# A change to a kernel

A Trainium2 kernel in raw Bass. Each change is traced through the code before it is run; then its result is given, and at the end why.

## The inputs

From the reference program:

~~~python
D_MODEL = 1024
BATCH = 1
SEQ = 512
DEPTH = 1
PLE_DIM = 256
HEAD_DIM = 64
D_CONF = 3 * D_MODEL // 8
D_SHORT = 3 * D_MODEL // 8
D_POOL = D_MODEL - D_CONF - D_SHORT
D_IN = 2 * D_CONF + 3 * D_SHORT + D_POOL
IN_SPLITS = tuple(int(v) for v in np.cumsum([D_CONF, D_CONF, D_SHORT, D_SHORT, D_SHORT]))
CONF_KERNEL = 31
SHORT_KERNEL = 3
POOL_WINDOWS = (2, 4, 8, 16)
N_POOL_GROUPS = len(POOL_WINDOWS)
POOL_GROUP = D_POOL // N_POOL_GROUPS
N_EXPERTS = 32
TOP_K = 4
D_EXPERT = D_MODEL
SWIGLU_LIMIT = 7.0
SWIGLU_ALPHA = 1.702
MOE_BLOCK = 128
LN_EPS = 1e-5
DEEPNORM_ALPHA = float((2 * DEPTH) ** 0.25)
DEEPNORM_BETA = float((8 * DEPTH) ** -0.25)
ATTN_WIDTH = D_MODEL // 2
ATTN_HEADS = 8
ATTN_HEAD_DIM = ATTN_WIDTH // ATTN_HEADS
DILATED_PAIRS = ((128, 1), (512, 4), (2048, 16))
ATTN_BLOCK = 128
ROPE_THETA = 10000.0
HGRN_WIDTH = D_MODEL - ATTN_WIDTH
HGRN_EXPAND = 128
HGRN_HEADS = HGRN_WIDTH // HGRN_EXPAND
HGRN_CHUNK = 16
NORM_EPS = 1e-6
def setup_inputs(seed=0):
    out = dict(first_inputs(seed))
    for name, value in second_inputs(seed + 1).items():
        if name != "x":
            out[name + "_2"] = value
    return out
def setup_inputs(seed=0):
    import zlib
    import numpy as np
    out = dict(_drawn_inputs(seed))
    spreads = {}
    factors = {'conv_a_b': 2.698,
     'ln_a_b': 3.908,
     'router_b': 2.71,
     'b_gate_up': 7.932,
     'b_down': 5.238,
     'norm1_w_2': 4.296,
     'hgrn_norm_w_2': 6.846,
     'norm2_w_2': 13.47,
     'final_norm_w_2': 7.444}
    for name, (base, spread) in spreads.items():
        noise = np.random.default_rng([zlib.crc32(name.encode()), seed]).standard_normal(out[name].shape)
        drawn = base * np.exp(spread * noise) if base else spread * noise
        out[name] = __import__('jax').numpy.asarray(drawn.astype(out[name].dtype))
    for name, factor in factors.items():
        out[name] = (out[name] * factor).astype(out[name].dtype)
    return out
~~~

## The kernel

This version passes the check below. Parts that the changes do not touch are left out, as marked.

~~~python
from contextlib import ExitStack
import numpy as np
import concourse.bass as bass
from concourse import mybir
ALU = mybir.AluOpType
ACT = mybir.ActivationFunctionType
AX = mybir.AxisListType
F32 = mybir.dt.float32
F32R = mybir.dt.float32r
I32 = mybir.dt.int32
U32 = mybir.dt.uint32
P = 128
S = 512
D = 1024
KT = D // P
TT = S // P
# ... lines 17 to 22 left out
E = 32
TOPK = 4
# ... lines 25 to 30 left out
CAP = 96
BLOCKS = (S * TOPK + E * (CAP - 1)) // CAP
TABLE = BLOCKS + 4
LEAST_BLOCKS = -(-S * TOPK // CAP)
MAX_PER_EXPERT = -(-S // CAP)
META = 64
NB_META = 57
META_T = META - 1
META_LAST = META - 2
CHUNKS = 2
ROUNDS = 3
GU_PIECES = 8
PIECES = 12
ORDER = [0, 1, 10, 11, 2, 3, 4, 5, 6, 7, 8, 9]
PLACE = [ORDER.index(i) for i in range(PIECES)]
# ... lines 46 to 66 left out
CH = 4096
# ... lines 68 to 99 left out
    def wait(self, but=0):
        self.eng.wait_ge(self.sem, self.base + self.n - but)
def build(nc, a):
    ctx = ExitStack()
    with ctx:
# ... lines 105 to 109 left out
        with ExitStack() as alias:
            ring_r = [alias.enter_context(nc.sbuf_tensor(f"ring_r{n}", [P, w], F32R)) for n, w in enumerate(parts)]
# ... lines 112 to 124 left out
        meta = sb("meta", [1, META], I32)
        small = sb("small", [P, 128])
        bank = [ctx.enter_context(nc.psum_tensor(f"bank{i}", [P, 512], F32)) for i in range(8)]
        def v(at, n):
            return room[:, at:at + n]
        def vr(at, n):
            return room_r[:, at:at + n]
        def ring_at(at, n, of=None):
# ... lines 133 to 136 left out
        def pcol(name, n=0):
            return par[:, PAR[name] + n:PAR[name] + n + 1]
        eps_ln, eps_rms = pcol("eps", 0), pcol("eps", 1)
        ident = cst[:, 0:P]
        ones = cst[:, P:2 * P]
        before = cst[:, 2 * P:3 * P]
        xT = v(0, KT * S).rearrange("p (k t) -> p k t", k=KT)
        x_hi = ring_at(5 * CH, KT * S, ring_r).rearrange("p (k t) -> p k t", k=KT)
        x_lo = ring_at(4 * CH, KT * S, ring_r).rearrange("p (k t) -> p k t", k=KT)
# ... lines 146 to 158 left out
        AV, AG, CG, BV, BG, PL = [0, 2, 4], [1, 3, 5], [6, 8, 10], [7, 9, 11], [14, 15, 16], [12, 13]
        mixT = [z[:, j, :] for j in AV + BG + PL]
        SPLIT = [0, 1, 2, 6, 7]
        mixT_hi = {k: vr(n * S, S) for n, k in enumerate(SPLIT)}
        mixT_lo = {k: vr(4096 + (AV + BG + PL)[k] * S, S) for k in SPLIT}
# ... lines 164 to 176 left out
        GT = vr(9216, S)
# ... lines 178 to 180 left out
        gmat = v(10880, TT * E).rearrange("p (i e) -> p i e", i=TT)
        pos = v(11008, TT * E).rearrange("p (i e) -> p i e", i=TT)
        logit = v(11136, TT * E).rearrange("p (i e) -> p i e", i=TT)
# ... lines 184 to 194 stand in the diff
        up_sb = v(5120, 512)
        sig_sb = v(5632, 512)
        act_sb = [v(6144, 512), v(6656, 512)]
        actT_hi = vr(2048, KT * P).rearrange("p (k s) -> p k s", k=KT)
        actT_lo = vr(3072, KT * P).rearrange("p (k s) -> p k s", k=KT)
# ... lines 200 to 202 left out
        w_hi = [vr(at, HW) for at in (20480, 22528, 14336, 9216)]
# ... lines 204 to 218 left out
        metaf = v(7168, META)
# ... lines 220 to 224 left out
        uT_hi = vr(0, KT * S).rearrange("p (k t) -> p k t", k=KT)
# ... lines 226 to 248 left out
        mixed_hi = [vr(15616, S), ring_at(3 * CH + 7 * S, S, ring_r), None, None] + [vr(8192 + k * S, S) for k in range(HG_HEADS)]
        hg_lo, hg_hi = (vr(at, HG_HEADS * S).rearrange("p (h t) -> p h t", h=HG_HEADS) for at in (0, 8192))
# ... lines 251 to 253 left out
        wo2_hi = [[vr(2048 + n * 1024, 2 * S), vr(4096 + n * 2048, 4 * S)] for n in range(2)]
        on = c2[:, 2 * S:6 * S].rearrange("p (j c) -> p j c", j=TT)
# ... lines 256 to 263 left out
        u2T_hi = vr(0, KT * S).rearrange("p (k t) -> p k t", k=KT)
        u2T_lo = vr(20480, KT * S).rearrange("p (k t) -> p k t", k=KT)
# ... lines 266 to 278 left out
        slot_dram = nc.dram_tensor("slot_rows", (TABLE * CAP, 4), U32).ap()
        names = """xT_in consts_in xtok_in start_in ln_rows_in late_in table_zeroed h_out scattered y_out z_ready z_evac
            pads_ready conv_ready sq_ready mean_ready var_ready std_ready ln_a_ready sgl_ready pool_in_ready
# ... lines 282 to 288 stand in the diff
            hmix_ready sc_ready sc_done e2_ready pn_ready pt_ready pt_evac pv_ready pv_evac o2_ready h3_ready
            u2T_hi u2T_lo f_ready fs_ready f_evac fhi_done flo_done kt_hi kt_lo fd_ready
            out_ready out_written pool_waited dve_steps pool_steps moe_dve lb_ready
# ... lines 292 to 307 left out
        def after(b, s):
            return b * PIECES + (s + 1)
# ... lines 310 to 324 left out
            q = 2 - n
            eng.wait_ge(chunk_in[q], 16 * (PRE_SLOT.count(q) + len(range(q, HALVES, RING2)) + 1))
            return slot(q).rearrange("p (k c) -> p k c", k=KT)
        def bdn_bank(g):
            return bank[3] if g == 6 else bank[5 * (g % 2)]
        def xt_bank(b, q):
            return bank[6 + q] if isinstance(b, int) and b == 0 else bank[q]
        def ffn_used(f):
            return 2 * f + 2 if f < FFN_T else 2 * FFN_T + (f - FFN_T) + 1
        block = ctx.enter_context(nc.Block())
        @block.sync
        def _(sp):
            x_rows = a["xT"].rearrange("p (k t) -> p k t", k=KT)
# ... lines 338 to 348 left out
                  .then_inc(chunk_in[PRE_SLOT[n]], 16)
            sp.wait_ge(s["meta_ready"], 3)
            T = sp.value_load(meta[0:1, META_T:META_T + 1], min_val=LEAST_BLOCKS, max_val=BLOCKS)
# ... lines 352 to 357 stand in the diff
                    elif i == 6:
                        sp.wait_ge(s["plep_ready"], 2 * TT)
                    elif i == 7:
                        sp.wait_ge(s["bdn_ready"], 2 * TT)
                    elif i == 8:
                        sp.wait_ge(s["pleg_ready"], 2 * TT)
                    sp.dma_start(raw_w[i], a["wmoe"][bass.ts(expert, 1), i].rearrange("o p n -> (o p) n"))\
# ... lines 365 to 367 left out
            sp.dma_start(rowvec[:, 0:D], a["rows"][2:3, :].broadcast_to([P, D])).then_inc(s["ln_rows_in"], 16)
            sp.dma_start(rowvec[:, D:2 * D], a["rows"][3:4, :].broadcast_to([P, D])).then_inc(s["ln_rows_in"], 16)
            def more_loads(b):
                with sp.If(b[0] < T):
# ... lines 372 to 374 left out
            with sp.Fori(1, BLOCKS, ROUNDS) as b:
                more_loads([b + q for q in range(ROUNDS)])
            for n in range(HALVES):
                if n < RING2:
                    sp.wait_ge(s["used"], last * PIECES + (PLACE[2 * n + 1] + 1))
# ... lines 380 to 382 left out
                if n == 1:
                    sp.wait_ge(s["y_out"], last * 16)
                    for i in range(TT):
                        sp.dma_start(acc[:, i, :], sum_dram[i * P:(i + 1) * P, :]).then_inc(sum_in[i], 16)
                if n == 2:
                    sp.wait_ge(s["used"], last * PIECES + (PLACE[7] + 1))
                    sp.dma_start(token_row[0:CAP, :], a["tokens"].broadcast_to([CAP, S])).then_inc(s["late_in"], 16)
# ... lines 390 to 394 left out
            for f in range(FFN_HALVES):
                if f == 0:
                    sp.wait_ge(s["vt_ready"], 8)
                elif f == 2:
                    sp.wait_ge(s["sc_done"], HEADS * TT)
                    sp.wait_ge(s["oT_ready"], TT)
                elif f >= FRAW:
                    sp.wait_ge(s["flo_done"], HALVES + WO_PARTS + f - FRAW + 1)
                sp.dma_start(fraw_w[f % FRAW], a["wf"][f]).then_inc(chunk_in[3 + f % FRAW], 16)
                if f == 2 * FRAW:
                    sp.wait_ge(s["o2_ready"], 2 * TT)
                    sp.dma_start(rowvec[:, 0:D], a["rows"][4:5, :].broadcast_to([P, D])).then_inc(s["ln_rows_in"], 16)
# ... lines 407 to 415 left out
        def _(pool):
            step = Steps(pool, s["pool_steps"])
# ... lines 418 to 424 left out
            for i in range(TT):
                pool.wait_ge(s["hn_ready"], TT)
                pool.tensor_tensor(acc[:, i, :], hn[:, i, :], rowvec[:, 0:D], ALU.mult).then_inc(s["h_ready"], 1)
                pool.wait_ge(s["h_ready"], 2 * i + 1)
# ... lines 429 to 439 stand in the diff
                for k in range(TOPK):
                    c = i * TOPK + k
                    pool.indirect_dma_start(slot_dram, bass.IndirectOffsetOnAxis(ap=dest[:, c:c + 1], axis=0),
# ... lines 443 to 448 left out
            T = pool.value_load(meta[0:1, META_T:META_T + 1], min_val=LEAST_BLOCKS, max_val=BLOCKS)
            def wait_counted(name, value):
                pool.wait_ge(s[name], value)
                pool.sem_inc(s["pool_waited"], 1)
            def gather(b):
                pool.tensor_copy(idx_tok[0:CAP, :], places[0:CAP, bass.ds(b, 1), 1]).then_inc(s["tok_kept"], 1)
                wait_counted("tok_kept", b + 1)
# ... lines 456 to 463 stand in the diff
            def rows_out(b):
                wait_counted("y_copied", b * 2 + 2)
                wait_counted("idx_kept", b * 2 + 2)
                pool.indirect_dma_start(sum_dram, bass.IndirectOffsetOnAxis(ap=idx_row[0:CAP, :], axis=0),
# ... lines 468 to 473 stand in the diff
                if not first:
# ... lines 475 to 488 stand in the diff
            pool.wait_ge(s["sum_begun"], 16 * TT)
            def more_pool(b):
                with pool.If(b[0] < T):
# ... lines 492 to 494 left out
            with pool.Fori(1, BLOCKS, ROUNDS) as b:
# ... lines 496 to 508 left out
        def _(act):
# ... lines 510 to 515 left out
            act.dma_start(rb[:, :], a["rb"].broadcast_to([P, E])).then_inc(s["consts_in"], 16)
            act.dma_start(eiota[:, :], a["eiota"].broadcast_to([P, E])).then_inc(s["consts_in"], 16)
            act.dma_start(pairs[:, :].bitcast(I32), a["pairs"]).then_inc(s["consts_in"], 16)
            act.dma_start(blockid[:, :], a["blockid"].broadcast_to([P, META])).then_inc(s["consts_in"], 16)
            def z_hi(c):
                chunk(act, c)
                act.activation(zw_hi[c], zw_raw[c], ACT.Copy).then_inc(s["zhi_done"], 1)
            act.wait_ge(s["xT_in"], 32)
            act.activation(x_hi[:, 0:KT // 2, :], xT[:, 0:KT // 2, :], ACT.Copy).then_inc(s["zhi_done"], 1)
            act.activation(x_hi[:, KT // 2:KT, :], xT[:, KT // 2:KT, :], ACT.Copy).then_inc(s["zhi_done"], 1)
            z_hi(1)
            for j in range(17):
# ... lines 528 to 531 left out
                act.activation(dst, bank[j % 4][:, :], ACT.Sigmoid if j in AG else ACT.Copy).then_inc(s["z_evac"], 1)
# ... lines 533 to 538 left out
            for rows in WO_ROWS:
                for n in range(2):
                    chunk(act, 5 + n)
                    act.activation(wo_hi[n][:, rows], wo_raw[n][:, rows], ACT.Copy).then_inc(s["zhi_done"], 1)
            def mix_hi(k):
                act.activation(mixT_hi[k], mixT[k], ACT.Copy).then_inc(s["zhi_done"], 1)
# ... lines 545 to 548 left out
            act.activation(rs_a, bank[5][:, :], ACT.Sqrt, bias=eps_ln, scale=1.0 / C_CONF).then_inc(s["std_ready"], 1)
            for i in range(2):
                act.wait_ge(s["pool_out_ready"], i + 1)
                act.activation(z[:, PL[i], :], bank[6 + i][:, :], ACT.Copy, scale=pcol("pool_scale", i))\
# ... lines 553 to 562 left out
            for i in range(TT):
                act.wait_ge(s["v1_ready"], i + 1)
                act.activation(rstd[:, i:i + 1], mva[:, i, 1:2], ACT.Sqrt, bias=eps_ln).then_inc(s["s1_ready"], 1)
# ... lines 566 to 568 left out
            for k in range(0, KT, 2):
                act.wait_ge(s["hnT_ready"], k + 1)
                act.activation(hT[:, k, :], bank[k][:, :], ACT.Identity, bias=pcol("ln1_b", k), scale=pcol("ln1_g", k))\
                   .then_inc(s["hT_done_a"], 1)
            act.wait_ge(s["router_ready"], 1)
            act.activation(lgT[0:E, :], bank[0][0:E, :], ACT.Copy).then_inc(s["lgT_ready"], 1)
            act.wait_ge(s["e_ready"], 1)
            act.activation(gate[:, :, :], gate[:, :, :], ACT.Exp).then_inc(s["e_ready"], 1)
            def split_hi(b, s_, first=False, end=None):
                landed(act, b, s_)
                if end is not None:
                    act.wait_ge(s["used"], after(end, PIECES + s_ - 4))
# ... lines 581 to 587 stand in the diff
                    act.wait_ge(s["used"], s_ - 3)
                elif s_ == 6:
                    act.wait_ge(s["plep_ready"], 2 * TT)
                elif s_ == 7:
                    act.wait_ge(s["bdn_ready"], 2 * TT)
                act.activation(w_hi[s_ % PAIRS], raw_w[ORDER[s_]], ACT.Copy)\
                   .then_inc(s["hi_done"], counted(first or end is not None, s_))
            def ple_gate(g):
# ... lines 596 to 600 left out
                act.activation(pproj[g % 4], bank[3 + g % 2][:, :], ACT.Copy).then_inc(s["ple_parts"], 1)
            act.wait_ge(s["h_ready"], 2 * TT)
            act.wait_ge(s["hnT_ready"], KT)
            def gathered_hi(b):
                act.wait_ge(s["xt_ready"], b + 1)
                for q in range(2):
                    ins = act.activation(xT_hi[:, 4 * q:4 * q + 4, 0:CAP],
                                         xt_bank(b, q)[:, 0:4 * CAP].rearrange("p (k s) -> p k s", k=4), ACT.Copy)
                ins.then_inc(s["x_hi"], 1)
            for g in range(2 * TT):
# ... lines 611 to 614 left out
                if g == 2 * TT - 2:
                    split_hi(0, 0, True)
                if g == 2:
                    act.wait_ge(s["gT_ready"], 1)
                    act.activation(GT, bank[6][:, :], ACT.Copy).then_inc(s["GT_ready"], 1)
# ... lines 620 to 628 stand in the diff
            def sigmoids(b, c):
                act.wait_ge(s["gate_done"], b * CHUNKS + (c + 1))
                act.activation(sig_sb[0:CAP, :], bank[2 * c][0:CAP, :], ACT.Sigmoid, scale=SW_ALPHA)\
                   .then_inc(s["sig_done"], 1)
            def turned_hi(b, c):
                act.wait_ge(s["turned"], b * CHUNKS + (c + 1))
# ... lines 635 to 640 stand in the diff
                for n in range(2):
                    act.activation(y_sb[0:CAP, n * 512:(n + 1) * 512], bank[6 + n][0:CAP, :], ACT.Copy,
                                   scale=gate_cur[0:CAP, :]).then_inc(s["y_copied"], 1)
            def first_chunk(b, first=False):
                sigmoids(b, 0)
                split_hi(b, 9, first)
                split_hi(b, 10, first)
# ... lines 648 to 654 stand in the diff
                half_in(act, h)
                act.activation(p_hi[h % RING2], p_raw[h % RING2], ACT.Copy).then_inc(s["fhi_done"], 1)
            def block_act(b):
                split_hi(b, 0)
# ... lines 659 to 667 stand in the diff
                first_chunk(b)
            def rest_act(b):
                sigmoids(last, 1)
                split_hi(b, 2, end=last)
                turned_hi(last, 1)
                split_hi(b, 3, end=last)
                half_hi(0)
                half_hi(1)
                outputs(last)
            def more_act(b):
                with act.If(b[0] < T):
# ... lines 679 to 681 left out
            with act.Fori(1, BLOCKS + 1, ROUNDS) as b:
                with act.If(b <= T):
                    more_act([b + q for q in range(ROUNDS)])
                    with act.If(T < b + ROUNDS):
                        rest_act(T)
            def deviation(i):
                act.wait_ge(s["v1_ready"], TT + i + 1)
                act.activation(rstd[:, i:i + 1], mva[:, i, 1:2], ACT.Sqrt, bias=eps_ln).then_inc(s["s2_ready"], 1)
            def mean_square(i):
# ... lines 691 to 693 left out
                act.activation(rstd[:, 4 + i:5 + i], rstd[:, 4 + i:5 + i], ACT.Sqrt, bias=eps_rms, scale=1.0 / D)\
                   .then_inc(s["ss_ready"], 1)
            def normed(i):
                act.wait_ge(s["x2_ready"], X2_ROOT[i])
                act.activation(un[:, i, :], h2[:, i, :], ACT.Copy, scale=rstd[:, 4 + i:5 + i]).then_inc(s["un_ready"], 1)
# ... lines 699 to 708 left out
            for k in range(KT):
                act.wait_ge(s["unT_ready"], k + 1)
                act.activation(uT_hi[:, k, :], bank[k][:, :], ACT.Copy, scale=pcol("norm1", k)).then_inc(s["uT_done_a"], 1)
# ... lines 712 to 714 left out
            for j in range(20):
# ... lines 716 to 722 left out
                else:
# ... lines 724 to 726 left out
                    act.activation(raw[:, m % 2, :], bank[j % 2][:, :], ACT.Copy).then_inc(s["p_evac"], 1)
# ... lines 728 to 739 left out
            def probs_out(u):
# ... lines 741 to 744 left out
                act.activation(pTa[i], bank[2 + u % 2][:, 0:(i + 1) * P], ACT.Copy).then_inc(s["pt_evac"], 1)
# ... lines 746 to 766 left out
            def wo_part_hi(q, n):
                out_rows(act, n)
                act.activation(wo2_hi[n][q], wo2_raw[n][:, wo_rows[q]], ACT.Copy).then_inc(s["fhi_done"], 1)
            def head_pair_hi(k):
                act.wait_ge(s["pv_evac"], 2 * k + 2)
                act.activation(mixed_hi[k], mixed[k], ACT.Copy).then_inc(s["fhi_done"], 1)
# ... lines 773 to 798 left out
            act.activation(hms, hms, ACT.Sqrt, bias=eps_rms, scale=1.0 / P).then_inc(s["ostd_ready"], 1)
# ... lines 800 to 804 left out
            for j in range(TT):
                act.wait_ge(s["hmix_ready"], j + 1)
                act.activation(hg_hi[:, :, j * P:(j + 1) * P], mix_hg[:, :, j * P:(j + 1) * P], ACT.Copy).then_inc(s["fhi_done"], 1)
            def ffn_hi(f):
# ... lines 809 to 813 left out
                act.activation(f_hi[f % FPAIRS], fraw_w[f % FRAW], ACT.Copy).then_inc(s["fhi_done"], 1)
            def tile_hi(k):
# ... lines 816 to 818 left out
                act.activation(kt_hi[:, k % 4, :], fact[:, k, :], ACT.Copy).then_inc(s["kt_hi"], 1)
# ... lines 820 to 826 left out
            for k in range(KT):
                act.wait_ge(s["unT_ready"], KT + k + 1)
                act.activation(u2T_hi[:, k, :], bank[k][:, :], ACT.Copy, scale=pcol("norm2", k)).then_inc(s["u2T_hi"], 1)
# ... lines 830 to 860 left out
        def _(pe):
# ... lines 862 to 872 left out
            def first_tile(j, ks):
                for k in ks:
                    ins = pe.matmul(bank[j][:, :], w0[:, j // 2, k, j % 2 * P:(j % 2 + 1) * P], xT[:, k, :], start=(k == 0), stop=(k == KT - 1),
                                    skip_group_check=True)
# ... lines 877 to 906 left out
            accumulate(bank[4][:, :], [(ones, z[:, t, :]) for t in AV]).then_inc(s["asum_ready"], 1)
# ... lines 908 to 913 left out
            accumulate(bank[5][:, :], [(ones, z[:, t, :]) for t in AG]).then_inc(s["var_ready"], 1)
# ... lines 915 to 948 left out
            for k in range(KT):
                hn_turn(TT - 1, k).then_inc(s["hnT_ready"], 1)
            for k in range(KT):
                pe.wait_ge(s["hT_done_v"] if k % 2 else s["hT_done_a"], k // 2 + 1)
                ins = pe.matmul(bank[0][0:E, :], rw[:, k, :], hT[:, k, :], start=(k == 0), stop=(k == KT - 1),
                                skip_group_check=True)
# ... lines 955 to 991 left out
            def gathered(b):
                pe.wait_ge(s["rows_in"], b * 16 + 16)
# ... lines 994 to 997 left out
            def bias_down(g):
                i, n = divmod(g, 2)
                if g >= 2:
                    pe.wait_ge(s["bdn_done"], g - 1)
# ... lines 1002 to 1011 left out
            for g in range(4, 2 * TT):
# ... lines 1013 to 1018 left out
                    gathered(0)
                bias_down(2 * g - 8)
                bias_down(2 * g - 7)
# ... lines 1022 to 1039 stand in the diff
                pe.wait_ge(s["lo_done"], after(b, s_))
                hi, lo = (w.rearrange("p (k h n) -> p k h n", k=2, h=2) for w in (w_hi[s_ % PAIRS], w_lo[i]))
                for q in range(2):
                    k = 2 * at + q
                    for h in range(2):
                        ins = product(bank[2 * c + h][:, :], xT_hi[:, k, :], xT_lo[:, k, :],
                                      hi[:, q, h, :], lo[:, q, h, :], False, k == KT - 1)
                        if k == KT - 1 and h == 0:
                            ins.then_inc(s["gate_done"], 1)
                ins.then_inc(s["used"], counted(first, s_))
            def down(b, s_, edge=False):
                i = ORDER[s_]
                d = i - GU_PIECES
                pe.wait_ge(s["lo_done"], after(b, s_))
                hi, lo = (w.rearrange("p (r c) -> p r c", r=2) for w in (w_hi[s_ % PAIRS], w_lo[i]))
# ... lines 1055 to 1060 left out
                ins.then_inc(s["used"], counted(edge, s_))
            def rest_of_down(b, last=False):
                pe.wait_ge(s["act_lo"], b * CHUNKS)
                down(b, 2, last)
# ... lines 1065 to 1072 stand in the diff
                    rest_of_down(b)
                gate_up(b, 4)
                gate_up(b, 5)
# ... lines 1076 to 1082 stand in the diff
                gate_up(b, 8)
                gate_up(b, 9)
                gathered(b + 1)
                if not first:
                    pe.wait_ge(s["y_copied"], b * 2)
                pe.wait_ge(s["act_lo"], b * CHUNKS + 1)
                down(b, 10)
                down(b, 11)
                turn(b, 1)
            block_pe(0, True)
            def sum_begun(i):
                pe.wait_ge(sum_in[i], 16)
                for n in range(2):
                    pe.matmul(bank[2 * i + n][:, :], ident, acc[:, i, n * 512:(n + 1) * 512], start=True, stop=False,
                              skip_group_check=True)
            def sum_ended(i):
                for n in range(2):
                    ins = pe.matmul(bank[2 * i + n][:, :], token_sel[0:CAP, i * P:(i + 1) * P],
                                    y_sb[0:CAP, n * 512:(n + 1) * 512], start=False, stop=True, skip_group_check=True)
# ... lines 1102 to 1111 left out
            def more_pe(b):
                with pe.If(b[0] < T):
                    block_pe(b[0], False)
                    if b[1:]:
                        more_pe(b[1:])
            with pe.Fori(1, BLOCKS + 1, ROUNDS) as b:
                with pe.If(b <= T):
                    more_pe([b + q for q in range(ROUNDS)])
                    with pe.If(T < b + ROUNDS):
# ... lines 1121 to 1127 stand in the diff
                for k in range(KT):
                    ins = pe.transpose(bank[k][:, i * P:(i + 1) * P], un[:, i, k * P:(k + 1) * P], ident)
                    if i == TT - 1:
                        ins.then_inc(s["unT_ready"], 1)
            def p_tile(j):
# ... lines 1133 to 1136 left out
                elif 6 <= j < 10:
                    pe.wait_ge(s["hsig_ready"], j - 1)
                elif 10 <= j < 14:
                    pe.wait_ge(s["p_evac_v"], j - 5)
                elif j >= 14:
# ... lines 1142 to 1337 left out
        def _(dve):
            step = Steps(dve, s["dve_steps"])
            def z_lo(c):
                dve.wait_ge(s["zhi_done"], 2 + c)
                dve.tensor_tensor(zw_lo[c], zw_raw[c], zw_hi[c].bitcast(F32), ALU.subtract).then_inc(s["zlo_done"], 1)
# ... lines 1343 to 1353 left out
            def conv(i):
# ... lines 1355 to 1365 left out
                dve.scalar_tensor_tensor(o[0], o[0], pcol("conv_a_b", i), o[1], ALU.add, ALU.add).then_inc(s["conv_ready"], 1)
# ... lines 1367 to 1388 left out
            for i in range(NC_T):
                dve.tensor_tensor(z[:, AV[i], :], z[:, AV[i], :], mu_a, ALU.subtract).then_inc(s["mean_ready"], 1)
            for i in range(2):
# ... lines 1392 to 1401 left out
                dve.tensor_tensor(dst, dst, src[:, POOL_PAD:PP], ALU.subtract).then_inc(s["pool_in_ready"], 1)
# ... lines 1403 to 1406 left out
            def mix_lo(k, ready):
                dve.wait_ge(s["zhi_done"], ready)
                dve.tensor_tensor(mixT_lo[k], mixT[k], mixT_hi[k].bitcast(F32), ALU.subtract).then_inc(s["zlo_done"], 1)
# ... lines 1410 to 1449 left out
            for k in range(1, KT, 2):
                dve.wait_ge(s["hnT_ready"], k + 1)
# ... lines 1452 to 1462 left out
            dve.tensor_reduce(mask, oh.rearrange("p i k e -> p i e k"), AX.X, ALU.add).then_inc(s["mask_ready"], 1)
# ... lines 1464 to 1468 left out
            step(dve.tensor_tensor(gate[:, :, :], gate[:, :, :], gsum[:, :].unsqueeze(2).broadcast_to([P, TT, TOPK]),
# ... lines 1470 to 1472 left out
            step(dve.tensor_tensor(ohw, oh, gate[:, :, :].unsqueeze(3).broadcast_to([P, TT, TOPK, E]), ALU.mult))
            dve.tensor_reduce(gmat, ohw.rearrange("p i k e -> p i e k"), AX.X, ALU.add).then_inc(s["gm_ready"], 1)
            dve.wait_ge(s["gm_ready"], 1)
            dve.wait_ge(s["mix_ready"], 2 * TT)
            dve.tensor_copy(gates, gmat.unsqueeze(2).broadcast_to([P, TT, 4, E])).then_inc(s["gm_ready"], 1)
# ... lines 1478 to 1481 left out
            for m in range(1, MAX_PER_EXPERT):
                step(dve.scalar_tensor_tensor(nblk, count, float(m * CAP), nblk, ALU.is_gt, ALU.add))
            step(dve.tensor_tensor_scan(end, ones[:, 0:E], nblk, 0.0, ALU.mult, ALU.add))
            step(dve.tensor_tensor(first_slot, end, nblk, ALU.subtract))
            step(dve.tensor_scalar(first_slot, first_slot, float(CAP), None, ALU.mult))
            step(dve.tensor_tensor(pos, bank[5][:, 0:TT * E].rearrange("p (i e) -> p i e", i=TT),
                                   first_slot.unsqueeze(1).broadcast_to([P, TT, E]), ALU.add))
            dve.wait_ge(s["gm_ready"], 1)
            step(dve.tensor_tensor(ohw, oh, pos.unsqueeze(2).broadcast_to([P, TT, TOPK, E]), ALU.mult))
            step(dve.tensor_reduce(destf[:, :].rearrange("p (i k) -> p i k", i=TT), ohw, AX.X, ALU.add))
            whole = small[:, 0:TT * TOPK]
            step(dve.tensor_scalar(whole, destf[:, :], 1.0 / CAP, 0.5 / CAP - 0.5, ALU.mult, ALU.add))
            step(dve.tensor_scalar(whole, whole, 12582912.0, None, ALU.add))
            step(dve.tensor_scalar(whole, whole, 12582912.0, None, ALU.subtract))
            step(dve.tensor_scalar(whole, whole, float(1 - CAP * TABLE), None, ALU.mult))
            step(dve.scalar_tensor_tensor(destf[:, :], destf[:, :], float(TABLE), whole, ALU.mult, ALU.add))
            dve.tensor_copy(dest[:, :], destf[:, :]).then_inc(s["dest_ready"], 1)
            be = cmp_be.rearrange("p (b e) -> p b e", e=E)
            step(dve.tensor_tensor(be, end.unsqueeze(1).broadcast_to([P, NB_META, E]),
# ... lines 1501 to 1507 stand in the diff
               .then_inc(s["meta_ready"], 1)
            dve.tensor_copy(meta[0:1, META_T:META], end[0:1, E - 1:E]).then_inc(s["meta_ready"], 1)
            dve.wait_ge(s["bdn_parts"], 1)
            dve.tensor_tensor(bdn_parts[2 * E:P, :], bdn[2 * E:P, :], bdn_parts[2 * E:P, :].bitcast(F32), ALU.subtract)\
               .then_inc(s["bdn_parts"], 1)
            dve.wait_ge(s["GT_ready"], 1)
# ... lines 1514 to 1522 stand in the diff
                dve.tensor_tensor(w_lo[i], raw_w[i], w_hi[s_ % PAIRS].bitcast(F32), ALU.subtract)\
                   .then_inc(s["lo_done"], counted(edge, s_))
            dve.wait_ge(s["h_out"], 16 * TT)
            def gathered_lo(b):
                dve.wait_ge(s["x_hi"], b + 1)
                for q in range(2):
                    ins = dve.tensor_tensor(xT_lo[:, 4 * q:4 * q + 4, 0:CAP],
                                            xt_bank(b, q)[:, 0:4 * CAP].rearrange("p (k s) -> p k s", k=4),
                                            xT_hi[:, 4 * q:4 * q + 4, 0:CAP].bitcast(F32), ALU.subtract)
                ins.then_inc(s["x_lo"], 1)
            def gated(g):
# ... lines 1534 to 1539 left out
                step(dve.scalar_tensor_tensor(part, part, ALPHA, plet, ALU.mult, ALU.add))
            def biased(g):
                part = acc[:, g // 2, g % 2 * 512:(g % 2 + 1) * 512]
                dve.wait_ge(s["bdn_ready"], g + 1)
                dve.tensor_tensor(part, part, bdn_bank(g)[:, :], ALU.add).then_inc(s["bdn_done"], 1)
# ... lines 1545 to 1555 left out
            T = dve.value_load(meta[0:1, META_T:META_T + 1], min_val=LEAST_BLOCKS, max_val=BLOCKS)
            last = dve.value_load(meta[0:1, META_LAST:META_LAST + 1], min_val=LEAST_BLOCKS - 1, max_val=BLOCKS - 1)
            def turned_lo(b, c):
                dve.wait_ge(s["act_hi"], b * CHUNKS + (c + 1))
                dve.tensor_tensor(actT_lo[:, 4 * c:4 * c + 4, 0:CAP],
                                  bank[4 + c][:, 0:4 * CAP].rearrange("p (k s) -> p k s", k=4),
                                  actT_hi[:, 4 * c:4 * c + 4, 0:CAP].bitcast(F32), ALU.subtract)\
                   .then_inc(s["act_lo"], 1)
            def activations(b, c):
                own = Steps(dve, s["moe_dve"], b * (2 * CHUNKS) + 2 * c)
                up, sig = up_sb[0:CAP, :], sig_sb[0:CAP, :]
                dve.wait_ge(s["used"], after(b, 5 + 4 * c))
                own.mark(dve.tensor_scalar(up, bank[2 * c + 1][0:CAP, :], 1.0 - LIMIT, 1.0 + LIMIT, ALU.max, ALU.min))
                dve.wait_ge(s["sig_done"], b * CHUNKS + (c + 1))
                own(dve.tensor_tensor(sig, bank[2 * c][0:CAP, :], sig, ALU.mult))
                dve.scalar_tensor_tensor(act_sb[c][0:CAP, :], sig, TOP_GATE, up, ALU.min, ALU.mult)\
                   .then_inc(s["act_ready"], 1)
# ... lines 1573 to 1640 left out
            dve.wait_ge(s["idx_kept"], T * 2)
# ... lines 1642 to 1657 left out
            for k in range(KT):
                dve.wait_ge(s["uT_done_a"], k + 1)
                dve.scalar_tensor_tensor(uT_lo[k], bank[k][:, :], pcol("norm1", k), uT_hi[:, k, :].bitcast(F32),
                                         ALU.mult, ALU.subtract).then_inc(s["uT_done_v"], 1)
# ... lines 1662 to 1667 left out
            dve.tensor_tensor(e1, l1, top, ALU.subtract).then_inc(s["lb_ready"], 1)
# ... lines 1669 to 1689 left out
            def rotate(m):
# ... lines 1691 to 1696 left out
                dve.tensor_tensor(qkT[:, m, :], qkT[:, m, :], swp[:, m % 2, :], ALU.add).then_inc(s["rot_done"], 1)
# ... lines 1698 to 1741 left out
            def masked(u):
# ... lines 1743 to 1745 left out
                dve.tensor_tensor_reduce(sc[i], bank[u % 2][:, 0:w], madd[:, S - w:S], -SCALE, -NEG * 4,
                                         ALU.add, ALU.min, att_s[:, i:i + 1]).then_inc(s["sc_done"], 1)
# ... lines 1748 to 1757 left out
            def head_pair_lo(k, part):
                dve.wait_ge(s["fhi_done"], HALVES + part)
                dve.tensor_tensor(mixed_lo[k], mixed[k], mixed_hi[k].bitcast(F32), ALU.subtract).then_inc(s["flo_done"], 1)
# ... lines 1761 to 1805 left out
            for i in range(TT):
                for n in range(2):
# ... lines 1808 to 1810 left out
                    dve.tensor_tensor(part, part, bank[g][:, :], ALU.add).then_inc(s["h3_ready"], 1)
# ... lines 1812 to 1814 left out
            for k in range(KT):
                dve.wait_ge(s["u2T_hi"], k + 1)
                dve.scalar_tensor_tensor(u2T_lo[:, k, :], bank[k][:, :], pcol("norm2", k), u2T_hi[:, k, :].bitcast(F32),
                                         ALU.mult, ALU.subtract).then_inc(s["u2T_lo"], 1)
# ... lines 1819 to 1834 left out
            def added(i, n):
                part = h2[:, i, n * 512:(n + 1) * 512]
                dve.tensor_tensor(part, part, bank[2 * i + n][:, :], ALU.add).then_inc(s["h3_ready"], 1)
# ... lines 1838 to 1851 left out
            dve.tensor_scalar(rstd[:, 1:2], rstd[:, 0:1], 1.0 / D, NORM_EPS, ALU.mult, ALU.add).then_inc(s["h3_ready"], 1)
# ... lines 1853 to 1890 left out
def kernel(**inputs):
# ... lines 1892 to 1934 left out
         np.tile(np.array([[LN_EPS, NORM_EPS]], np.float32), (P, 1)), c.pop("expert")], axis=1)
# ... lines 1936 to 1946 left out
    bgu = np.zeros((P, 4 * 512), np.float32)
# ... lines 1948 to 1960 left out
~~~

## The check

Each version is built for the chip and then run in the instruction-level simulator with its race detector on. The run must end, and the outputs must be finite and agree with the reference within bounds. A version can fail by a data race, a semaphore race, a deadlock, NaN or inf, wrong values, a read of memory that it has not written, or a refusal by the build. The simulator fills memory that was never written with NaN and refuses most reads of bytes that still belong to an earlier tile.

## Change 1, to the kernel above

~~~diff
--- before.py
+++ after.py
@@ -184,11 +184,9 @@
         cmp_be = v(4096, NB_META * E)
         plet = v(6656, S)
         lgT = v(6016, S)
-        braw = v(20480, 4 * 512)
-        bias_tab = vr(12288, 4 * 512)
-        sel_cur = vr(7680, P)
+        bias_wide = v(12288, 4 * 512)
+        bias_row = v(4096, 4 * 512)[CAP:CAP + 1, :]
         spare_cols = vr(0, 4 * KT * P).rearrange("p (k s) -> p k s", k=4 * KT)[:, :, CAP:P]
-        sel_all = v(7808, NB_META)
         xg = v(4096, D)
         xT_hi = vr(0, KT * P).rearrange("p (k s) -> p k s", k=KT)
         xT_lo = vr(1024, KT * P).rearrange("p (k s) -> p k s", k=KT)
@@ -282,7 +280,7 @@
             pool_ready short_ready zhi_done zlo_done lgT_ready pool_out_ready mixT_ready mix_ready mix_evac v1_ready s1_ready hn_ready hT_done_a
             hT_done_v hnT_ready h_ready router_ready mask_ready pos_ready e_ready meta_ready dest_ready
             gm_ready gT_ready GT_ready bdn_parts pleg_ready plep_ready ple_parts ple_evac bdn_ready bdn_done idx_in sum_begun
-            idx_kept tok_kept rows_in bias_in bias_one bias_hi bias_split sel_ready hi_done lo_done used gate_done
+            idx_kept tok_kept rows_in bias_in bias_spread seeded hi_done lo_done used gate_done
             sig_done act_ready xt_ready x_hi x_lo turned act_hi act_lo y_copied row_sel_ready sums_ready c2_in s2_ready x2_ready ss_ready
             un_ready unT_ready uT_done_a uT_done_v p_ready p_evac hsig_ready rot_done fK_ready lv_ready lv_upd
             lv_copied asum_ready p_evac_v vt_ready vt_evac o_ready o_evac ostd_ready on_ready oT_ready
@@ -352,6 +350,9 @@
             last = sp.value_load(meta[0:1, META_LAST:META_LAST + 1], min_val=LEAST_BLOCKS - 1, max_val=BLOCKS - 1)
             def block_loads(b, first):
                 expert = sp.value_load(meta[0:1, bass.ts(b, 1)], min_val=0, max_val=E - 1)
+                if not first:
+                    sp.wait_ge(s["bias_spread"], b)
+                sp.dma_start(bias_row, a["bgu"][bass.ts(expert, 1), :]).then_inc(s["bias_in"], 16)
                 for i in range(PIECES):
                     if not first:
                         sp.wait_ge(s["used"], after(b, PLACE[i]) if i >= 10 else after(b - 1, PLACE[i]))
@@ -429,11 +430,6 @@
                 pool.tensor_tensor(acc[:, i, :], acc[:, i, :], rowvec[:, D:2 * D], ALU.add).then_inc(s["h_ready"], 1)
                 pool.wait_ge(s["h_ready"], 2 * i + 2)
                 pool.dma_start(h_dram[i * P:(i + 1) * P, :], acc[:, i, :]).then_inc(s["h_out"], 16)
-            pool.wait_ge(s["hnT_ready"], KT)
-            pool.dma_start(braw, a["bgu"]).then_inc(s["bias_in"], 16)
-            pool.wait_ge(s["bias_in"], 16)
-            up_bias = braw.rearrange("p (c h n) -> p c h n", c=CHUNKS, h=2)[0:2 * E, :, 1, :]
-            pool.tensor_scalar(up_bias, up_bias, 1.0, None, ALU.add).then_inc(s["bias_one"], 1)
             pool.wait_ge(s["table_zeroed"], 16)
             pool.wait_ge(s["dest_ready"], 1)
             for i in range(TT):
@@ -456,8 +452,11 @@
                 pool.indirect_dma_start(xg[0:CAP, :], None, h_dram,
                                         bass.IndirectOffsetOnAxis(ap=idx_tok[0:CAP, :], axis=0))\
                     .then_inc(s["rows_in"], 16)
-            def select(b):
-                pool.tensor_copy(sel_cur, sel_all[:, bass.ds(b, 1)].broadcast_to([P, P])).then_inc(s["sel_ready"], 1)
+            def spread_bias(b, first):
+                wait_counted("bias_in", b * 16 + 16)
+                if not first:
+                    wait_counted("seeded", b * CHUNKS)
+                pool.partition_broadcast(bias_wide, bias_row).then_inc(s["bias_spread"], 1)
             def keep_rows(b):
                 pool.tensor_copy(idx_row[0:CAP, :], places[0:CAP, bass.ds(b, 1), 0]).then_inc(s["idx_kept"], 1)
                 pool.tensor_copy(gate_cur[0:CAP, :], places[0:CAP, bass.ds(b, 1), 2].bitcast(F32)).then_inc(s["idx_kept"], 1)
@@ -468,6 +467,8 @@
                                         y_sb[0:CAP, :], None, bounds_check=S + CAP - 1, compute_op=ALU.add)\
                     .then_inc(s["y_out"], 16)
             def block_pool(b, first):
+                if not first:
+                    spread_bias(b, first)
                 wait_counted("rows_in", b * 16 + 16)
                 wait_counted("xt_ready", b + 1)
                 gather(b + 1)
@@ -475,14 +476,12 @@
                     rows_out(b - 1)
                     wait_counted("y_out", b * 16)
                 keep_rows(b)
-                wait_counted("used", after(b, PLACE[4]))
-                select(b + 1)
             gather(0)
+            spread_bias(0, True)
             for i in range(TT):
                 if i == TT - 1:
                     pool.wait_ge(s["pleg_ready"], 2 * TT)
                     step(pool.memset(spare_cols.bitcast(F32), 0.0))
-                    select(0)
                 pool.wait_ge(s["bdn_done"], 2 * i + 2)
                 pool.dma_start(sum_dram[i * P:(i + 1) * P, :], acc[:, i, :]).then_inc(s["sum_begun"], 16)
             block_pool(0, True)
@@ -581,7 +580,7 @@
                 elif not first or s_ >= 8:
                     act.wait_ge(s["used"], after(b, s_ - 4))
                 elif s_ == 0:
-                    act.wait_ge(s["bias_split"], 1)
+                    pass
                 elif s_ == 1:
                     act.wait_ge(s["ple_evac"], 2 * TT)
                 elif s_ in (4, 5):
@@ -620,9 +619,6 @@
                 if g == 0:
                     act.wait_ge(s["late_in"], 32)
                     act.activation(bdn_parts, bdn, ACT.Copy).then_inc(s["bdn_parts"], 1)
-                if g == 1:
-                    act.wait_ge(s["bias_one"], 1)
-                    act.activation(bias_tab, braw, ACT.Copy).then_inc(s["bias_hi"], 1)
             act.wait_ge(s["meta_ready"], 3)
             T = act.value_load(meta[0:1, META_T:META_T + 1], min_val=LEAST_BLOCKS, max_val=BLOCKS)
             last = act.value_load(meta[0:1, META_LAST:META_LAST + 1], min_val=LEAST_BLOCKS - 1, max_val=BLOCKS - 1)
@@ -635,6 +631,20 @@
                 act.activation(actT_hi[:, 4 * c:4 * c + 4, 0:CAP],
                                bank[4 + c][:, 0:4 * CAP].rearrange("p (k s) -> p k s", k=4), ACT.Copy)\
                    .then_inc(s["act_hi"], 1)
+            def seeds(b, c, first=False):
+                if c == 0:
+                    act.wait_ge(s["bias_spread"], b + 1)
+                    if first:
+                        act.wait_ge(s["bdn_done"], 2 * TT)
+                    else:
+                        act.wait_ge(s["x_lo"], b + 1)
+                elif not first:
+                    act.wait_ge(s["act_ready"], b * CHUNKS)
+                for h in range(2):
+                    q = 2 * c + h
+                    ins = act.activation(bank[q][:, :], bias_wide[:, q * 512:(q + 1) * 512], ACT.Identity if h else ACT.Copy,
+                                         **(dict(bias=ones[:, 0:1]) if h else {}))
+                ins.then_inc(s["seeded"], 1)
             def outputs(b):
                 act.wait_ge(s["used"], after(b + 1, 3))
                 act.wait_ge(s["idx_kept"], b * 2 + 2)
@@ -648,7 +658,10 @@
                 turned_hi(b, 0)
                 split_hi(b, 11, first)
             split_hi(0, 1, True)
-            for s_ in range(4, 9):
+            seeds(0, 0, True)
+            split_hi(0, 4, True)
+            seeds(0, 1, True)
+            for s_ in range(5, 9):
                 split_hi(0, s_, True)
             first_chunk(0, True)
             def half_hi(h):
@@ -659,9 +672,12 @@
                 sigmoids(b - 1, 1)
                 gathered_hi(b)
                 split_hi(b, 1)
+                seeds(b, 0)
                 split_hi(b, 2)
                 turned_hi(b - 1, 1)
-                for s_ in range(3, 8):
+                split_hi(b, 3)
+                seeds(b, 1)
+                for s_ in range(4, 8):
                     split_hi(b, s_)
                 outputs(b - 1)
                 split_hi(b, 8)
@@ -1022,18 +1038,12 @@
             pe.wait_ge(s["meta_ready"], 3)
             T = pe.value_load(meta[0:1, META_T:META_T + 1], min_val=LEAST_BLOCKS, max_val=BLOCKS)
             pe.wait_ge(s["ple_parts"], 2 * TT - 1)
-            pe.wait_ge(s["bias_split"], 1)
             def turn(b, c):
                 pe.wait_ge(s["act_ready"], b * CHUNKS + (c + 1))
                 for r in range(4):
                     ins = pe.transpose(bank[4 + c][:, r * CAP:(r + 1) * CAP],
                                        act_sb[c][0:CAP, r * P:(r + 1) * P], ident[0:CAP, 0:CAP])
                 ins.then_inc(s["turned"], 1)
-            def biases(c):
-                for h in range(2):
-                    q = 2 * c + h
-                    pe.matmul(bank[q][:, :], sel_cur, bias_tab[:, q * 512:(q + 1) * 512], start=True, stop=False,
-                              skip_group_check=True)
             def gate_up(b, s_, first=False):
                 i = ORDER[s_]
                 c, at = divmod(i, 4)
@@ -1065,8 +1075,7 @@
                 down(b, 3)
             def block_pe(b, first):
                 pe.wait_ge(s["x_lo"], b + 1)
-                pe.wait_ge(s["sel_ready"], b + 1)
-                biases(0)
+                pe.wait_ge(s["seeded"], b * CHUNKS + 1)
                 gate_up(b, 0, first)
                 gate_up(b, 1, first)
                 if not first:
@@ -1076,7 +1085,7 @@
                 if first:
                     pe.wait_ge(s["ple_parts"], 2 * TT)
                     pe.wait_ge(s["bdn_done"], 2 * TT)
-                biases(1)
+                pe.wait_ge(s["seeded"], b * CHUNKS + 2)
                 gate_up(b, 6)
                 gate_up(b, 7)
                 turn(b, 0)
@@ -1121,7 +1130,6 @@
                         sum_begun(0)
                         rest_of_down(T, True)
                         token_sums(T)
-            pe.wait_ge(s["sel_ready"], T + 1)
             pe.wait_ge(s["x2_ready"], X2_FIRST[TT - 1])
             for i in range(TT):
                 pe.wait_ge(s["un_ready"], i + 1)
@@ -1501,7 +1509,6 @@
                                    blockid[:, 0:NB_META].unsqueeze(2).broadcast_to([P, NB_META, E]), ALU.is_le))
             step(dve.tensor_reduce(metaf[:, 0:NB_META], be, AX.X, ALU.add))
             step(dve.tensor_scalar(metaf[:, 0:NB_META], metaf[:, 0:NB_META], float(E - 1), None, ALU.min))
-            step(dve.tensor_scalar(sel_all, metaf[:, 0:NB_META], pcol("expert"), None, ALU.is_equal))
             dve.tensor_copy(meta[0:1, 0:NB_META], metaf[0:1, 0:NB_META]).then_inc(s["meta_ready"], 1)
             step(dve.tensor_scalar(metaf[0:1, META_LAST:META_LAST + 1], end[0:1, E - 1:E], -1.0, None, ALU.add))
             dve.tensor_copy(meta[0:1, META_LAST:META_LAST + 1], metaf[0:1, META_LAST:META_LAST + 1])\
@@ -1514,9 +1521,6 @@
             for r in (1, 3):
                 rows = slice(r * E, (r + 1) * E)
                 dve.tensor_tensor(GT[rows, :], bank[6][rows, :], GT[rows, :].bitcast(F32), ALU.subtract).then_inc(s["GT_ready"], 1)
-            dve.wait_ge(s["bias_hi"], 1)
-            dve.tensor_tensor(bias_tab[E:2 * E, :], braw[E:2 * E, :], bias_tab[E:2 * E, :].bitcast(F32), ALU.subtract)\
-               .then_inc(s["bias_split"], 1)
             def split_lo(b, s_, edge=False):
                 i = ORDER[s_]
                 dve.wait_ge(s["hi_done"], after(b, s_))
~~~

### Trace

1. The diff in order.
 - Buffers: `braw`, `bias_tab`, `sel_cur`, `sel_all` go; `bias_wide` (room 12288 to 14335) and `bias_row` (room 4096 to 6143, partition 96) come.
 - Semaphores: `bias_one`, `bias_hi`, `bias_split`, `sel_ready` go; `bias_spread`, `seeded` come.
 - sync: one row DMA of `bgu` per block.
 - pool: the whole-table load and the +1 go; `spread_bias` replaces `select`.
 - scalar: `split_hi(0,0)` loses its wait; the table rounding goes; `seeds` writes banks 0 to 3, placed after split 1 and around splits 3 and 4.
 - tensor: `biases(0)` and `biases(1)` go; waits on `seeded` come.
 - vector: `sel_all` and the table residual go.

2. `bias_row` memory. `xg`, `up_sb` and `sig_sb` share its columns but are used on rows 0:CAP = 0:96; the row is partition 96. `cmp_be` covers columns 4096 up to 4096 + 57*32 = 5920 on all partitions, but its reduce precedes the copies that raise `meta_ready`, and sync waits for 3 first. That overlap is ordered.

3. `bias_row` reuse. The load of block 1 waits `bias_spread` >= 1, block 2 waits 2, the last block T-1 waits T-1. Pool raises it once per block on the completed broadcast. At most one bias DMA is in flight, so `bias_in` reaching 16*(b+1) means block b's row has landed. Closed.

4. `bias_wide` reuse. `spread_bias(1)` waits `seeded` >= 2, and the increments sit on the last activation of `seeds(0,0)` and `seeds(0,1)`. ACT is in-order, and each increment is on the second of two activations. `w_hi` starts at 20480, 22528, 14336 and 9216; none reaches 12288 to 14335. Closed.

5. Does the pool order cycle with ACT? For b = 1, pool needs `seeded` 2, from block 0's second seed, which ACT issues before `first_chunk(0)`. `seeds(1,0)` needs `bias_spread` 2, which pool gives at the head of `block_pool(1)`. Before that come `xt_ready` 1 and the row gather. For a middle block, `rows_out(b-2)` in `block_pool(b-1)` needs `y_copied` of block b-2, issued in `block_act(b-1)`, ahead of `seeds(b,0)`. No cycle there. At the start `seeds(0,0,True)` waits `bdn_done` 8; the vector order around that point is left out, so nothing is asserted about it.

6. Lost wait at `s_ == 0`. It guarded w_hi[0] at 20480, where `braw` lay; `braw` is gone. ACT also has `hnT_ready` KT and `h_ready` 8 before it. Other earlier tenants are not printed.

7. Bank access order. `seeds(b,0)` waits `x_lo` b+1, so the vector engine has finished its read of banks 0 and 1 as `xt_bank`; that engine waited `x_hi` b+1 first, so ACT's own `gathered_hi` reads are complete too. `seeds(b,1)` waits `act_ready` 2b, so block b-1's chunk 1 has read banks 2 and 3. PE waits `seeded` 2b+1 and 2b+2. No bank collision appears.

8. Operands. ACT writes fp32 to PSUM, one 2 KiB bank each. The up halves (q = 1, 3) use Identity with a bias of ones, standing for the removed +1. The broadcast is SBUF to SBUF, so GpSimd does not touch PSUM. Row `expert` of `bgu` is the same row that the selector picked from rows 0:E; the host fill is left out.

9. Does the first product add to the seed? Previously `pe.matmul(bank[q], sel_cur, bias_tab, start=True, stop=False)` cleared and set the written bits on all 512 columns. Now the only PE writes after the seed are `product(bank[2 * c + h][:, :], ..., False, k == KT - 1)`, with start False. The Trainium skill's page on PSUM says ScalarE writes neither set nor clear these bits, and that a matmul without the first flag adds where the bit is set and overwrites where it is clear. So the result depends on what PE left there.

10. Bits in banks 0 and 1 for block 1. `xt_bank(1, q)` is `bank[q]`; it is read as `[:, 0:4 * CAP]`, that is, four transposed pieces of 96 columns, 384 in all, made by `gathered(b + 1)`. Its body is partly left out, but `turn` shows the form: `pe.transpose(bank[4 + c][:, r * CAP:(r + 1) * CAP], ...)` with no flag argument, each one its own group. A transpose that opens a group clears the bits of the entire 2 KiB bank in the quadrants it writes, and sets only its own columns. After the fourth piece only columns 288:384 can be set; 0:288 are clear. Columns 384:512 are written by no piece and are cleared by any of them.

11. Follow block 1. ACT writes the bias into bank 0 and bank 1, all 512 columns. `gate_up(1, 0)` issues its first product at k = 0 with start False. At columns 384:512, and at 0:288, the bit is clear: the product replaces the bias and sets the bit, and later products add to it. At 288:384 the bias survives. So chunk 0 of gate loses its bias, and chunk 0 of up loses bias and the +1, on about 416 of 512 columns. The same happens at every b up to T-1, since `gathered(b + 1)` runs again each block.

12. Banks 2 and 3 for b >= 1. The last PE writer in the loop is the previous block's full-width products, so all 512 bits stay set and the seed is added. Chunk 1 is right there; in block 0 it is right if the bits were set, and that state comes from omitted lines.

13. Magnitude. T is at least LEAST_BLOCKS = 22, so at least 21 blocks are hit. `b_gate_up` is scaled by 7.932, and the lost +1 changes `up` from u + 1 to roughly u before the clamp at `1.0 - LIMIT`. These values pass the sigmoid product and reach y. Nothing becomes infinite; the values were written and are finite.

14. Weighing. The new memory accesses are ordered by `bias_spread`, `seeded`, `x_lo` and `act_ready`. The unprinted vector order at the start leaves a small chance of a stall. The fault in steps 10 and 11 holds on every schedule: the seed in banks 0 and 1 is overwritten from block 1 on. The forecast is finite outputs outside the bounds.

Verdict before the run: it gives wrong values (chance of passing: 5 in 100).

### Result

The version failed with a data race.

~~~text
RaceCondition: Serialization hazard (Pool instruction with Q7 core 6 reading SBUF partitions 96-111 then Pool instruction with Q7 core 0 reading SBUF partitions 96-111): the earlier instruction completes at semaphore $157 >= 16 and engine Pool has only waited for $157 >= 0 when the current instruction issues; two Q7 cores both reading, or both writing, the same 16 SBUF partitions at the same time can corrupt data and hang the Pool engine (seen on trn2 hardware). Make the Pool engine wait for the earlier instruction's completion before it issues the current one.
Earlier instruction:
I-784 :  PL DMACopy out=[dt.float32@room_set+4096:[[24576, 96], [1, 1024]]] in=[dt.float32@h_rows_set:[[1024, 512], [1, 1024]], dt.uint32@idx_tok_set:[[1, 96], [1, 1]], R[Pool_last_index_782]] queue=qPoolDynamic mode=Copy oob_is_err=True cce_op=AluOpType.bypass single_packet=False ant_dge_precooked=False  update:S[rows_in]+=16
Current instruction:
I-787 :  PL PartitionBroadcast out=[dt.float32@room_set+12288:[[24576, 128], [1, 2048]]] in=[dt.float32@room_set+2363392:[[24576, 1], [1, 2048]]] isa_opcode=240 verify=True op_name=PartitionBroadcast _channels=128  update:S[bias_spread]++1
~~~

## Trying a fix

The earlier instruction, I-784, is the row gather into `xg`; it completes at `rows_in`, $157 >= 16, and core 6 reads partitions 96-111 for it. The current one, I-787, is the added `partition_broadcast(bias_wide, bias_row)`: its input starts at partition 96, so core 0 reads 96-111. `gather(0)` is followed directly by `spread_bias(0, True)`, which waits for `bias_in` but not `rows_in`; Pool has waited for 0. Block 1 repeats this; `gather(b + 1)` follows the broadcast without a wait for `bias_spread`, though its `tok_kept` wait, on a later Pool copy, already covers the broadcast. The repair tried here puts a wait for `rows_in` and one for `bias_spread` inside `spread_bias`. Behind the race stand steps 9 to 11: the seeds of banks 0 and 1 need full-width written bits, which only PE can set, after `x_lo` and before ACT writes.

~~~diff
--- before.py
+++ after.py
@@ -281,5 +281,5 @@
             hT_done_v hnT_ready h_ready router_ready mask_ready pos_ready e_ready meta_ready dest_ready
             gm_ready gT_ready GT_ready bdn_parts pleg_ready plep_ready ple_parts ple_evac bdn_ready bdn_done idx_in sum_begun
-            idx_kept tok_kept rows_in bias_in bias_spread seeded hi_done lo_done used gate_done
+            idx_kept tok_kept rows_in bias_in bias_spread bits_set seeded hi_done lo_done used gate_done
             sig_done act_ready xt_ready x_hi x_lo turned act_hi act_lo y_copied row_sel_ready sums_ready c2_in s2_ready x2_ready ss_ready
             un_ready unT_ready uT_done_a uT_done_v p_ready p_evac hsig_ready rot_done fK_ready lv_ready lv_upd
@@ -457,5 +457,7 @@
                 if not first:
                     wait_counted("seeded", b * CHUNKS)
+                wait_counted("rows_in", b * 16 + 16)
                 pool.partition_broadcast(bias_wide, bias_row).then_inc(s["bias_spread"], 1)
+                wait_counted("bias_spread", b + 1)
             def keep_rows(b):
                 pool.tensor_copy(idx_row[0:CAP, :], places[0:CAP, bass.ds(b, 1), 0]).then_inc(s["idx_kept"], 1)
@@ -470,5 +472,4 @@
                 if not first:
                     spread_bias(b, first)
-                wait_counted("rows_in", b * 16 + 16)
                 wait_counted("xt_ready", b + 1)
                 gather(b + 1)
@@ -635,9 +636,8 @@
                 if c == 0:
                     act.wait_ge(s["bias_spread"], b + 1)
-                    if first:
-                        act.wait_ge(s["bdn_done"], 2 * TT)
-                    else:
-                        act.wait_ge(s["x_lo"], b + 1)
-                elif not first:
+                    act.wait_ge(s["bits_set"], b + 1)
+                elif first:
+                    act.wait_ge(s["bdn_done"], 2 * TT)
+                else:
                     act.wait_ge(s["act_ready"], b * CHUNKS)
                 for h in range(2):
@@ -661,6 +661,7 @@
             seeds(0, 0, True)
             split_hi(0, 4, True)
+            split_hi(0, 5, True)
             seeds(0, 1, True)
-            for s_ in range(5, 9):
+            for s_ in range(6, 9):
                 split_hi(0, s_, True)
             first_chunk(0, True)
@@ -1076,4 +1077,9 @@
             def block_pe(b, first):
                 pe.wait_ge(s["x_lo"], b + 1)
+                for h in range(2):
+                    for r in range(4):
+                        ins = pe.matmul(bank[h][:, r * P:(r + 1) * P], ident, ones, start=(r == 0), stop=False,
+                                        skip_group_check=True)
+                ins.then_inc(s["bits_set"], 1)
                 pe.wait_ge(s["seeded"], b * CHUNKS + 1)
                 gate_up(b, 0, first)
~~~

The broadcast now starts after its block's gather has landed, and the next gather after the broadcast; both waits name work already issued, so neither blocks. Four matmuls per bank set all 512 columns' bits before ACT seeds banks 0 and 1, so the products add. Risks: left-out uses of `pool_waited`, the unprinted vector order before `bdn_done` 8, the unprinted state of banks 2 and 3 in block 0, and earlier tenants of the bias buffers. A pass is somewhat more likely than not. Chance of passing: 60 in 100.

The patched version failed with a data race.

~~~text
RaceCondition: Single-core race (core 0)
READ(room_r) without proper synchronization with prior op WRITE(room_r) which is Pool instruction #47, but this READ is only synchronized with Pool instructions through #43.
Prior Instruction I-799 :  PL Memset wait:S[pleg_ready]>=8 out=[dt.float32@room_r_set+96:[[24576, 128], [128, 32], [1, 32]]] mode=Const constant=0  update:S[pool_steps]++1
Current Instruction I-3111 :  PE Matmult wait:S[lo_done]>=1 out=[dt.float32@bank0_set:[[512, 128], [1, 512]]] in=[dt.float32r@room_r_set+20480:[[24576, 128], [1, 512]], dt.float32r@room_r_set:[[24576, 128], [1, 128]]] start_tensor_calc=False stop_tensor_calc=False tile_size=(128, 128) tile_position=(0, 0) 
~~~

### A second try, on top of the first

The first fault is gone: the check passes I-787's place and reports one that the race had hidden. I-799 is Pool's memset of `spare_cols`, columns 96:128 of each 128-wide block at the start of the room; it is Pool instruction #47. I-3111 is PE's product into bank 0, whose second input covers the 128 columns of the first block at room 0, hence the spare ones too; PE is ordered only after Pool #43. The old `select(0)` stood behind the memset, and PE waited for `sel_ready` before `biases(0)`. Change 1 removed both. `bias_spread` cannot replace them, because `spread_bias(0, True)` precedes the memset. A repair must signal the memset's completion to PE before its first product. A dedicated semaphore does that without putting the broadcast behind the loop's DMAs.

~~~diff
--- before.py
+++ after.py
@@ -281,5 +281,5 @@
             hT_done_v hnT_ready h_ready router_ready mask_ready pos_ready e_ready meta_ready dest_ready
             gm_ready gT_ready GT_ready bdn_parts pleg_ready plep_ready ple_parts ple_evac bdn_ready bdn_done idx_in sum_begun
-            idx_kept tok_kept rows_in bias_in bias_spread bits_set seeded hi_done lo_done used gate_done
+            idx_kept tok_kept rows_in bias_in bias_spread bits_set spare_zeroed seeded hi_done lo_done used gate_done
             sig_done act_ready xt_ready x_hi x_lo turned act_hi act_lo y_copied row_sel_ready sums_ready c2_in s2_ready x2_ready ss_ready
             un_ready unT_ready uT_done_a uT_done_v p_ready p_evac hsig_ready rot_done fK_ready lv_ready lv_upd
@@ -483,5 +483,6 @@
                 if i == TT - 1:
                     pool.wait_ge(s["pleg_ready"], 2 * TT)
-                    step(pool.memset(spare_cols.bitcast(F32), 0.0))
+                    pool.memset(spare_cols.bitcast(F32), 0.0).then_inc(s["spare_zeroed"], 1)
+                    pool.wait_ge(s["spare_zeroed"], 1)
                 pool.wait_ge(s["bdn_done"], 2 * i + 2)
                 pool.dma_start(sum_dram[i * P:(i + 1) * P, :], acc[:, i, :]).then_inc(s["sum_begun"], 16)
@@ -1077,4 +1078,6 @@
             def block_pe(b, first):
                 pe.wait_ge(s["x_lo"], b + 1)
+                if first:
+                    pe.wait_ge(s["spare_zeroed"], 1)
                 for h in range(2):
                     for r in range(4):
~~~

PE now waits for the memset's own increment before block 0, at the place where it used to wait for `sel_ready`. Pool reaches the memset without needing any product of block 0, as before, so no printed wait forms a cycle. The later blocks follow in PE order. Risks remain in left-out lines: an absolute count on `pool_steps` or `pool_waited`, the order that the removed final `sel_ready` wait gave, and the written bits of banks 2 and 3 in block 0. Chance of passing: 62 in 100.

The patched version passed the check.

The passing run confirms that no reported race remains; the patched version was not run on a chip. It cures both races. Both `rows_in` and `bias_spread` waits, the eight matmuls before `bits_set` and the moved `seeds(0, 1, True)` were not tested alone. Whether those eight matmuls were needed rests on the partly left-out `gathered`. The written bits of banks 2 and 3 in block 0, and the dropping of `bdn_done` before the first seed, rest on left-out lines. The first try's "neither blocks" is true only in that neither wait can deadlock: each holds Pool until the awaited work completes. It gives up part of the change: PE opens banks 0 and 1 again.

## Why change 1 failed

The rule comes from the first message: two Q7 cores may not both read, or both write, the same 16 SBUF partitions while the earlier Pool instruction is incomplete. Cores are counted from the operand's start partition. Before the change `select` copied `sel_all` from partition 0, so no such operand was there. Why core 6 reads in the gather is not visible in its printed operands, whose SBUF sides cover 96 partitions from 0. A chip is exposed too: this hazard is real on trn2 and can corrupt data or hang Pool.

The second race has another rule: a read needs an order after the write that fills its bytes, also where those bytes are only padding of a full-width operand. `sel_ready` had carried that order beside its own data, since `select(0)` stood behind the memset's `step`.

The trace in hindsight. Step 8 has a gap. Its sentence "The broadcast is SBUF to SBUF, so GpSimd does not touch PSUM" is true, but the step never asked which cores read partition 96 or which Pool instruction was still in flight. Step 2 compared bytes only. Step 14's "The new memory accesses are ordered" is false: none of the semaphores that it names makes Pool wait for the gather before the broadcast. Its forecast of finite but wrong values missed the race. The call order `gather(0)`, `spread_bias(0, True)` was printed, as was the start row `CAP:CAP + 1` with CAP = 96.

Step 1 listed `sel_ready` among the semaphores that go, but no step asked what else it ordered. The memset of `spare_cols` before `select(0)` was printed, and the second run showed the loss.

Steps 9 to 12 argue a further fault by the PSUM page's rule: the transposes of `gathered(b + 1)` clear written bits in banks 0 and 1, so the ScalarE seed is overwritten. The arithmetic holds (288 + 128 = 416 columns), but part of `gathered` is not printed, and no run reached those values without the first try's matmuls. The patched version does not depend on it: PE sets the bits of all 512 columns of both banks before each block's first seed.

To carry over. When a Pool compute instruction has an operand that does not start at partition 0, count its Q7 cores from that start. Look before and after it for Pool instructions, indirect DMAs included, that may have another core on the same 16 partitions, with both cores reading or both writing. Pool must wait for the earlier of the two to complete before it issues the later one. When a semaphore is removed, list every earlier read and write that its wait also ordered, on the signalling engine and on those that it had waited for, and check that each order still needed is kept by another wait or an explicit drain.
